# A change to a kernel

A Trainium2 kernel in Tile. Each change is traced through the code before it is run; then its result is given, and at the end why.

## The inputs

From the reference program:

~~~python
D_MODEL = 1024
BATCH = 1
SEQ = 512
DEPTH = 2
N_MEM = 256
HEAD_DIM = 64
MIX_WIDTH = 3 * D_MODEL // 4
MIX_HEADS = MIX_WIDTH // HEAD_DIM
MEM_HEADS = 4
MEM_WIDTH = MEM_HEADS * HEAD_DIM
NSA_KV_GROUPS = 4
NSA_GROUP_SIZE = MIX_HEADS // NSA_KV_GROUPS
KV_WIDTH = NSA_KV_GROUPS * HEAD_DIM
CMP_BLOCK = 32
CMP_STRIDE = 16
CMP_HIDDEN = 2 * HEAD_DIM
SEL_BLOCK = 64
SEL_TOPN = 16
WINDOW = 512
NSA_Q_BLOCK = 64
FORCE_SCORE = 1.0e4
NSA_IN = MIX_WIDTH + 6 * KV_WIDTH + 3 * MIX_HEADS + MEM_WIDTH
DECAY_LORA = 64
ICLR_LORA = 64
GATE_LORA = 160
RW_SHIFT = 3 * MIX_WIDTH + DECAY_LORA + ICLR_LORA + GATE_LORA
RW_IN = RW_SHIFT + MEM_WIDTH
GN_EPS = 64e-5
FFN_HIDDEN = -(-8 * D_MODEL // (3 * 256)) * 256
N_NSA = (DEPTH + 1) // 2
N_RWKV = DEPTH // 2
RMS_EPS = 1e-6
NEG_INF = -1e30
DEPTH_2 = 1
MEM_LEN = 256
D_MIX = D_MODEL
SSD_DIM = D_MIX // 2
SSD_HEAD_DIM = 64
SSD_HEADS = SSD_DIM // SSD_HEAD_DIM
SSD_GROUPS = 2
SSD_STATE = 64
CONV_K = 4
CHUNK = 128
SB_HEAD_DIM = 64
def setup_inputs(seed=0):
    out = dict(first_inputs(seed))
    for name, value in second_inputs(seed + 1).items():
        if name != "x":
            out[name + "_2"] = value
    return out
def setup_inputs(seed=0):
    import zlib
    import numpy as np
    out = dict(_drawn_inputs(seed))
    spreads = {}
    factors = {'norm_mem': 7.57,
     'rw_w2': 8.0,
     'rw_k_k': 2.924,
     'rw_lnx_b': 5.107,
     'norm_mix_g_2': 2.809,
     'conv_b_2': 4.397,
     'ssd_norm_g_2': 6.049,
     'sb_norm_g_2': 5.12,
     'norm_xa_g_2': 8.0,
     'norm_mem_g_2': 8.0,
     'norm_ff_g_2': 10.319,
     'final_g_2': 8.081}
    for name, (base, spread) in spreads.items():
        noise = np.random.default_rng([zlib.crc32(name.encode()), seed]).standard_normal(out[name].shape)
        drawn = base * np.exp(spread * noise) if base else spread * noise
        out[name] = __import__('jax').numpy.asarray(drawn.astype(out[name].dtype))
    for name, factor in factors.items():
        out[name] = (out[name] * factor).astype(out[name].dtype)
    return out
~~~

## The kernel

This version passes the check below. Parts that the changes do not touch are left out, as marked.

~~~python
from contextlib import ExitStack
import numpy as np
import concourse.bass as bass
import concourse.tile as tile
from concourse import mybir
from concourse._compat import with_exitstack
F32 = mybir.dt.float32
F32R = mybir.dt.float32r
AF = mybir.ActivationFunctionType
ALU = mybir.AluOpType
AX = mybir.AxisListType
PSUM = bass.MemoryType.PSUM
S = 512
D = 1024
KD = D // 128
FH = 2816
N_MEM = 256
# ... lines 18 to 25 left out
    return np.asarray(s, dtype=np.float32)
def head_order():
    return [(2 * gp + half) * 3 + r for gp in range(2) for r in range(3) for half in range(2)]
class Pack:
# ... lines 30 to 33 left out
    def dram(self, shape, make):
        name = f"in_{self.n}_dram"
        self.n += 1
        t = self.nc.dram_tensor(name, list(shape), F32, kind="ExternalInput").ap()
        self.jobs.append((name, tuple(shape), make))
        return t
    def arrays(self, inputs):
        out = {}
        for name, shape, make in self.jobs:
            a = np.ascontiguousarray(make(inputs))
            assert a.shape == shape and a.dtype == np.float32, (name, a.shape, shape, a.dtype)
            out[name] = a
        return out
class Kern:
    def __init__(self, ctx, tc, pack, out):
        self.ctx, self.tc, self.nc, self.pack, self.out = ctx, tc, tc.nc, pack, out
        ent = ctx.enter_context
        self.cp = ent(tc.tile_pool(name="consts", bufs=1))
        self.wp = ent(tc.tile_pool(name="weights", bufs=2))
        self.tp = ent(tc.tile_pool(name="tiles", bufs=1))
        self.sp = ent(tc.tile_pool(name="small", bufs=4))
# ... lines 55 to 61 stand in the diff
        return f"{s}_{self.count}"
    def t(self, tag, shape=(128, S), dtype=F32):
        return self.tp.tile(list(shape), dtype, name=self.uid(tag), tag=tag, bufs=self.bufs[tag])
    def small(self, shape, tag, bufs=4):
        pool = self.sp if tag in ("rcol", "rbc") else self.php
        return pool.tile(list(shape), F32, name=self.uid(tag), tag=tag, bufs=bufs)
    def ph(self, shape, tag, bufs=1, dtype=F32):
        return self.php.tile(list(shape), dtype, name=self.uid(tag), tag=tag, bufs=bufs)
    def const(self, shape):
        return self.cp.tile(list(shape), F32, name=self.uid("c"))
    def psum(self, tag="g", shape=(128, S)):
        if tag in ("g", "n"):
            return self.pp.tile(list(shape), F32, name=self.uid(tag), tag=tag, bufs={"g": 2, "n": 1}[tag])
        return self.phs.tile(list(shape), F32, name=self.uid(tag), tag=tag, bufs=self.phs_bufs[tag])
    def load_const(self, array):
        array = np.ascontiguousarray(array, np.float32)
        t = self.ph(array.shape, self.uid("const"))
        self.nc.gpsimd.dma_start(t, self.pack.dram(array.shape, lambda inputs: array))
        return t
    def load_vecs(self, specs):
        total = sum(n for _, n, _ in specs)
        t = self.const((128, total))
        fs = [f for _, _, f in specs]
        self.nc.scalar.dma_start(t, self.pack.dram((128, total), lambda inputs: np.concatenate(
            [f(inputs) for f in fs], axis=1)))
        at = 0
        self.v = {}
        for name, n, _ in specs:
            self.v[name] = t[:, at:at + n]
            at += n
    def stream(self, specs):
        nc = self.nc
        groups, cur = [], []
        for s in specs:
            if cur and sum(c[1] * c[2] for c in cur) + s[1] * s[2] > 2048:
                groups.append(cur)
                cur = []
            cur.append(s)
        if cur:
            groups.append(cur)
        for gr in groups:
            size = sum(c[1] * c[2] for c in gr)
            def make(inputs, gr=gr):
                parts = []
                for f, nk, ncol in gr:
                    a = f(inputs)
                    assert a.shape == (nk * 128, ncol), (a.shape, nk, ncol)
                    parts.append(a.reshape(nk, 128, ncol).transpose(1, 0, 2).reshape(128, nk * ncol))
                return np.concatenate(parts, axis=1)
            raw = self.wp.tile([128, 2048], F32, name=self.uid("wr"), tag="wr")
            nc.sync.dma_start(raw[:, :size], self.pack.dram((128, size), make))
            at = 0
            for _, nk, ncol in gr:
                n = nk * ncol
                hi = self.wp.tile([128, 1024], F32R, name=self.uid("wh"), tag="wh")
                lo = self.wp.tile([128, 1024], F32R, name=self.uid("wl"), tag="wl")
                r = raw[:, at:at + n]
                nc.scalar.activation(hi[:, :n], r, AF.Copy)
                nc.vector.tensor_tensor(lo[:, :n], r, hi[:, :n].bitcast(F32), op=ALU.subtract)
                at += n
                yield (hi[:, :n].rearrange("p (k c) -> p k c", k=nk),
                       lo[:, :n].rearrange("p (k c) -> p k c", k=nk))
    def mm3(self, out, a, b, start, stop):
        mm = self.nc.tensor.matmul
        mm(out, a[0], b[0], start=start, stop=False, skip_group_check=True)
        mm(out, a[0], b[1], start=False, stop=False, skip_group_check=True)
        mm(out, a[1], b[0], start=False, stop=stop, skip_group_check=True)
    def gemm(self, ws, count, xs, evac, n=S):
        nk = len(xs)
        for i in range(count):
            w = next(ws)
            ps = self.psum("g", (128, n))
            for k in range(nk):
                self.mm3(ps, (w[0][:, k, :], w[1][:, k, :]), xs[k], k == 0, k == nk - 1)
            evac(i, ps)
    def gemm_tok(self, ws, xs, evac, tag):
        pss = [self.psum("g" if i < 2 else tag) for i in range(4)]
        for k0 in range(0, KD, 2):
            w = next(ws)
            for i in range(4):
                tok = slice(i * 128, i * 128 + 128)
                for k in range(2):
                    x = xs[k0 + k]
                    self.mm3(pss[i], (x[0][:, tok], x[1][:, tok]), (w[0][:, k, :], w[1][:, k, :]),
# ... lines 146 to 148 left out
    def split(self, src, g=None, n=S, tag="h", dst=None):
        nc = self.nc
        hi, lo = dst or (self.t(tag, (128, n), F32R), self.t(tag, (128, n), F32R))
        if g is None:
            nc.scalar.activation(hi, src, AF.Copy)
            nc.vector.tensor_tensor(lo, src, hi.bitcast(F32), op=ALU.subtract)
        else:
            nc.scalar.activation(hi, src, AF.Copy, scale=g)
            nc.vector.scalar_tensor_tensor(lo, src, g, hi.bitcast(F32), op0=ALU.mult, op1=ALU.subtract)
        return hi, lo
    def sumsq(self, acc, k, src, n=S):
        nc = self.nc
        if k == 0:
            nc.scalar.activation(acc, src, AF.Square)
        else:
            sq = self.t("tmp", (128, n))
            nc.scalar.activation(sq, src, AF.Square)
            nc.gpsimd.tensor_tensor(acc, acc, sq, op=ALU.add)
    def rstd(self, acc, n, width, eps):
        nc = self.nc
        nt = n // 128
        ps = self.psum("n", (128, nt))
        for i in range(nt):
            nc.tensor.matmul(ps[:, i:i + 1], acc[:, i * 128:(i + 1) * 128], self.ones, start=True, stop=True)
        col = self.small((128, 4), "rcol")
        nc.vector.tensor_scalar(col[:, :nt], ps[:, :nt], 1.0 / width, eps, op0=ALU.mult, op1=ALU.add)
        nc.scalar.activation(col[:, :nt], col[:, :nt], AF.Sqrt)
        nc.vector.reciprocal(col[:, :nt], col[:, :nt])
        pb = self.psum("n", (128, n))
        for i in range(nt):
            nc.tensor.transpose(pb[:, i * 128:(i + 1) * 128], col[:, i:i + 1].to_broadcast([128, 128]), self.ident)
        bc = self.small((128, n), "rbc", 2)
        nc.scalar.activation(bc, pb, AF.Copy)
        return col, bc
    def norm(self, g, eps):
        acc = self.t("tmp")
        xs = [self.split(self.res[k], self.v[g][:, k:k + 1], tag="x") for k in range(KD)]
        for k in range(KD):
            self.sumsq(acc, k, self.res[k])
        return xs, *self.rstd(acc, S, D, eps)
    def mem_kv(self, ws, name, g, eps, heads, hd):
        nc = self.nc
        memT = self.pack.dram((128, KD, N_MEM), lambda I: I[name][0].T.reshape(KD, 128, N_MEM).transpose(1, 0, 2))
        acc = self.t("tmp", (128, N_MEM))
        xs = []
        raw = [self.t("x", (128, 2, N_MEM)) for _ in range(KD // 2)]
        for k in range(0, KD, 2):
            nc.scalar.dma_start(raw[k // 2], memT[:, k:k + 2, :])
        for k in range(KD):
            xs.append(self.split(raw[k // 2][:, k % 2], self.v[g][:, k:k + 1], n=N_MEM))
        for k in range(KD):
            self.sumsq(acc, k, raw[k // 2][:, k % 2], N_MEM)
        col, bc = self.rstd(acc, N_MEM, D, eps)
        kts = []
        def evac(i, ps):
            kt = self.wp.tile([128, N_MEM], F32, name=self.uid("mk"), tag="mk", bufs=4)
            nc.vector.tensor_tensor(kt, ps, bc, op=ALU.mult)
            kts.append(kt)
        self.gemm(ws, heads * hd // 128, xs, evac, n=N_MEM)
        width = heads * hd
        v = self.wp.tile([128, 2, heads, 128], F32, name=self.uid("mv"), tag="mv", bufs=1)
        if hd == 64:
            nc.gpsimd.memset(v, 0.0)
        pss = [self.psum("g", (128, width)) for _ in range(2)]
        nk = 1024 // width
        for k0 in range(0, KD, nk):
            w = next(ws)
            for i in range(2):
                for k in range(nk):
                    x = xs[k0 + k]
                    tok = slice(i * 128, (i + 1) * 128)
                    self.mm3(pss[i], (x[0][:, tok], x[1][:, tok]), (w[0][:, k, :], w[1][:, k, :]),
                             k0 + k == 0, k0 + k == KD - 1)
        for i in range(2):
            ps = pss[i].rearrange("p (h d) -> p h d", h=heads)
            if hd == 64:
                for half in range(2):
                    nc.scalar.activation(v[:, i, half::2, half * 64:half * 64 + 64], ps[:, half::2, :], AF.Copy,
                                         scale=col[:, i:i + 1])
            else:
                nc.scalar.activation(v[:, i], ps, AF.Copy, scale=col[:, i:i + 1])
        return kts, v
    def mem_kv_specs(self, fk, fv, width):
        specs = [(lambda I, c=c: fk(I)[:, c:c + 128], KD, 128) for c in range(0, width, 128)]
        nk = 1024 // width
        return specs + [(lambda I, k0=k0: fv(I)[k0 * 128:(k0 + nk) * 128], nk, width) for k0 in range(0, KD, nk)]
    def mem_attention(self, qs, kts, v, heads, hd, scale, ts, tp):
# ... lines 236 to 238 left out
        def scores(n):
            m, half = divmod(n, per)
            rows = slice(half * hd, half * hd + hd)
# ... lines 242 to 283 left out
    def nsa(self):
        nc = self.nc
        mm = nc.tensor.matmul
        kts, v = self.mem_kv(self.stream(self.mem_kv_specs(
            lambda I: I["w_mem_kv"][0][:, :256], lambda I: I["w_mem_kv"][0][:, 256:], 256)),
            "mem", "norm_mem_0", 1e-6, 4, 64)
        xs, col, bc = self.norm("norm1_0", 1e-6)
# ... lines 291 to 301 left out
        specs = [spec_cols(np.arange(base[n] + 128 * i, base[n] + 128 * i + 128)) for n in ("kc", "vc") for i in range(2)]
# ... lines 303 to 309 left out
        wo_specs = []
        perm = np.concatenate([heads_cols(order), np.arange(768, 1024)])
        for rows in (np.concatenate([perm[:384], perm[768:]]), perm[384:768]):
            for j in range(KD):
                wo_specs.append((lambda I, rows=rows, j=j: I["w_o"][0][rows, j * 128:(j + 1) * 128], len(rows) // 128, 128))
        ws = self.stream(specs)
        wo = self.stream(wo_specs)
# ... lines 317 to 336 left out
        for b in range(2):
# ... lines 338 to 342 left out
            def evac(i, ps):
                for half in range(2):
                    rows = slice(half * 64, half * 64 + 64)
# ... lines 346 to 351 left out
            ph = self.psum("pt", (128, 5, 31))
            for j in range(16):
                mm(ph, w1[:, j * 128:(j + 1) * 128], dup[:, :, 2 * j:2 * j + 481:16], start=(j == 0), stop=(j == 15))
            pb = self.small((128, 1), "posb")
# ... lines 356 to 376 left out
        gates = self.ph((128, 4, 36), "gates")
# ... lines 378 to 400 left out
        def evac_k(i, ps):
# ... lines 402 to 404 left out
            for half in range(2):
                rows = slice(half * 64, half * 64 + 64)
# ... lines 407 to 413 left out
        def evac_q(m, ps):
            q = q32[m] = self.t("tmp")
            nc.vector.scalar_tensor_tensor(q, ps, 0.125, bc, op0=ALU.mult, op1=ALU.mult)
            for half in range(2):
                rows, other = slice(half * 64, half * 64 + 64), slice(64 - half * 64, 128 - half * 64)
# ... lines 419 to 447 left out
        qm = []
        def evac_qm(i, ps):
# ... lines 450 to 453 left out
        mix, po, bias = {}, {}, {}
        def scores(n):
            m, half, b = n // 4, n // 2 % 2, n % 2
            gp, g = m // 3, 2 * (m // 3) + half
            rows = slice(half * 64, half * 64 + 64)
# ... lines 459 to 475 left out
        def values(n, pts, z):
# ... lines 477 to 485 left out
            for js in ((0,), (1,), (2, 3)):
# ... lines 487 to 495 left out
                for j in js:
                    n_ = S - 128 * j
                    mm(po[m][:, 128 * j:], vt[:, j, b * 4 + 2 * gp + half, :], t[:, where[j]:where[j] + n_],
                       start=False, stop=(n % 4 == 3 and j == 3), skip_group_check=True)
            if n % 4 == 3:
                mix[m] = self.split(po[m])
        nxt = scores(0)
        cross = self.mem_attention(qm, kts, v, 4, 64, 0.125, "s", "pt")
# ... lines 504 to 508 left out
        self.gemm(wo, KD, [mix[0], mix[1], mix[2]] + cross, self.add_res)
        self.gemm(wo, KD, [mix[3], mix[4], mix[5]], self.add_res)
    def rwkv(self):
        nc = self.nc
        mm = nc.tensor.matmul
        decay = float(np.exp(-0.5))
        W = lambda I: I["rw_w_in"][0]
        kts, mv = self.mem_kv(self.stream(self.mem_kv_specs(
            lambda I: I["w_mem_kv"][1][:, :256], lambda I: I["w_mem_kv"][1][:, 256:], 256)),
            "mem", "norm_mem_1", 1e-6, 4, 64)
        xs, col, bc = self.norm("norm1_1", 1e-6)
        def spec_cols(c0, n=128):
            def f(I):
                a = np.zeros((D, 128), np.float32)
                a[:, :n] = W(I)[:, c0:c0 + n]
                return a
            return (f, KD, 128)
        specs = [spec_cols(2304), spec_cols(2432), spec_cols(2560, 32)]
# ... lines 527 to 538 stand in the diff
        causal = self.load_const(np.where(own, sl < tl, sl <= tl))
        off1 = self.load_const((s_ // 32 == t_ // 32) & (s_ // 16 < t_ // 16))
        off2 = self.load_const(own & (s_ // 32 < t_ // 32))
        bd = self.load_const(own)
        headsel = self.load_const(sh == np.arange(2)[None, :])
        reset = self.load_const(np.broadcast_to(np.arange(256)[None, :] % 64 != 0, (128, 256)))
        mask16 = self.load_const((s_ // 16 == t_ // 16).reshape(128, 8, 16))
        unit16 = self.load_const(np.broadcast_to((np.arange(128)[:, None] % 16 == np.arange(16)[None, :])[:, None, :],
                                                 (128, 4, 16)))
        la, lg = self.ph((128, 768), "la"), self.ph((128, 2, 768), "lg")
        nc.gpsimd.dma_start(la, self.pack.dram((128, 768), lambda I: np.concatenate([I["rw_w2"][0], I["rw_a2"][0]])))
        nc.gpsimd.dma_start(lg[:, 0], self.pack.dram((128, 768), lambda I: I["rw_g2"][0][:128]))
        nc.gpsimd.dma_start(lg[:32, 1], self.pack.dram((32, 768), lambda I: I["rw_g2"][0][128:]))
        omm = self.ph((128, 21), "omm")
        nc.vector.tensor_scalar(omm, self.v["mu"], -1.0, 1.0, op0=ALU.mult, op1=ALU.add)
        half_w0, half_a0, half_ka, rest_ka = (self.ph((128, 6), n) for n in ("hw0", "ha0", "hka", "rka"))
        nc.vector.tensor_scalar(half_w0, self.v["w0"], 0.5, None, op0=ALU.mult)
        nc.vector.tensor_scalar(half_a0, self.v["a0"], 0.5, None, op0=ALU.mult)
        nc.vector.tensor_scalar(half_ka, self.v["k_a"], 0.5, None, op0=ALU.mult)
        nc.vector.tensor_scalar(rest_ka, self.v["k_a"], -0.5, 1.0, op0=ALU.mult, op1=ALU.add)
        def shifted(ps, c, tag):
            z = self.t("tmp")
            nc.vector.tensor_tensor(z, ps, bc, op=ALU.mult)
            o = self.t(tag)
            nc.scalar.activation(o, z, AF.Copy, scale=omm[:, c:c + 1])
            nc.vector.scalar_tensor_tensor(o[:, 1:], z[:, :S - 1], self.v["mu"][:, c:c + 1], o[:, 1:],
                                           op0=ALU.mult, op1=ALU.add)
            return o
        lora = [self.ph((128, S), "lora%d" % i) for i in range(3)]
        def evac_lora(i, ps):
            o = shifted(ps, 18 + i, "tmp")
            if i == 0:
                nc.scalar.activation(lora[0][:64], o[:64], AF.Tanh)
                nc.scalar.activation(lora[0][64:], o[64:], AF.Copy)
            else:
                nc.scalar.activation(lora[i], o, AF.Tanh, scale=0.5)
                nc.vector.tensor_scalar(lora[i], lora[i], 0.5, 0.5, op0=ALU.mult, op1=ALU.add)
# ... lines 576 to 583 stand in the diff
                nc.scalar.activation(sq, t, AF.Square, scale=self.v["k_k"][:, p:p + 1])
                pn = self.psum("n", (128, 8))
                for j in range(4):
                    mm(pn[:, 2 * j:2 * j + 2], sq[:, j * 128:(j + 1) * 128], headsel, start=True, stop=True)
                nc.vector.tensor_copy(inv[:, p, :], pn)
        def evac_qm(i, ps):
            qm.append(self.t("h"))
            nc.vector.tensor_tensor(qm[i], ps, bc, op=ALU.mult)
        def invert(ps_):
# ... lines 593 to 601 stand in the diff
        E1 = self.ph((128, 4, 65), "E1")
        nc.gpsimd.memset(E1[:, :, 0:1], 1.0)
        c4 = lambda t: t.rearrange("p (c x) -> p c x", x=64)
        wide = lambda t: t[:, None, :].to_broadcast([128, 4, 128])
        AR, et, bon, st = {}, {}, {}, {}
        Ys, mix = {}, {}
        def elementwise(n):
            p, q = divmod(n, 2)
            B, K, V = BKV[q]
            pc, cols = slice(128 * p, 128 * p + 128), slice(256 * q, 256 * q + 256)
            r, k, v = (rkv[p, i][:, cols] for i in range(3))
            vec = lambda t: t[:, p:p + 1]
            two = lambda: self.t("tmp", (128, 2, 256))
            alt = lambda: self.small((128, 2, 256), "rbc", 2)
            t1, t2, t3 = (alt(), alt(), two()) if n % 2 else (two(), two(), two())
            sg, L, a, kk, e2, k2 = t1[:, 0], t1[:, 1], t2[:, 0], t2[:, 1], t3[:, 0], t3[:, 1]
            ps = self.psum("g", (128, 256))
            mm(ps, la[:64, pc], lora[0][:64, cols], start=True, stop=True)
            nc.scalar.activation(sg, ps, AF.Tanh, scale=0.5, bias=vec(half_w0))
            nc.vector.tensor_scalar(sg, sg, 0.5, 0.5, op0=ALU.mult, op1=ALU.add)
            nc.vector.tensor_tensor_scan(L, reset, sg, 0.0, op0=ALU.mult, op1=ALU.add)
            nc.scalar.activation(E1[:, :, 1:], c4(L), AF.Exp, scale=-decay)
            nc.scalar.activation(e2, L, AF.Exp, scale=decay)
            ps = self.psum("g", (128, 256))
            mm(ps, la[64:, pc], lora[0][64:, cols], start=True, stop=True)
            nc.scalar.activation(a, ps, AF.Tanh, scale=0.5, bias=vec(half_a0))
            invw = kk.rearrange("p (h d) -> p h d", h=4)
            nc.gpsimd.tensor_copy(invw, inv[:, p, 4 * q:4 * q + 4, None].to_broadcast([128, 4, 64]))
            pb = self.psum("g", (128, 256))
            for i in range(2):
                nc.tensor.transpose(pb[:, i * 128:(i + 1) * 128], invw[:, 2 * i:2 * i + 2].rearrange("p h d -> p (h d)"),
                                    self.ident)
            nc.vector.scalar_tensor_tensor(kk, k, vec(self.v["k_k"]), pb, op0=ALU.mult, op1=ALU.mult)
            nc.vector.tensor_scalar(k2, a, vec(half_ka), vec(rest_ka), op0=ALU.mult, op1=ALU.add)
            nc.vector.tensor_tensor(k2, k2, k, op=ALU.mult)
            nc.vector.scalar_tensor_tensor(a, a, 1.0, kk, op0=ALU.add, op1=ALU.mult)
            A = AR[n] = self.ph((128, 4, 128), "AR", 4)
            e = et[n] = self.small((128, 4), "et")
            nc.vector.tensor_copy(e, E1[:, :, 64])
            for h in range(2):
                rows = slice(64 * h, 64 * h + 64)
                own_, other = slice(64 * h, 64 * h + 64), slice(64 - 64 * h, 128 - 64 * h)
                nc.vector.scalar_tensor_tensor(A[rows, :, own_], c4(kk[rows]), -1.0, E1[rows, :, 0:64],
                                               op0=ALU.mult, op1=ALU.mult)
                nc.vector.scalar_tensor_tensor(B[rows, :, own_], c4(a[rows]), 0.5, c4(e2[rows]),
                                               op0=ALU.mult, op1=ALU.mult)
                nc.gpsimd.tensor_tensor(K[rows, :, own_], c4(k2[rows]), c4(e2[rows]), op=ALU.mult)
                nc.vector.tensor_tensor(A[rows, :, other], c4(r[rows]), E1[rows, :, 1:], op=ALU.mult)
                nc.scalar.activation(V[rows, :, own_], c4(v[rows]), AF.Copy)
            nc.vector.scalar_tensor_tensor(sg, r, vec(self.v["r_k"]), k2, op0=ALU.mult, op1=ALU.mult)
            ps = self.psum("g", (128, 256))
            mm(ps, bd, sg, start=True, stop=True)
# ... lines 654 to 660 stand in the diff
                if rhs is None:
                    nc.tensor.transpose(ps[:, i], lhsT[:, i], self.ident)
                else:
                    mm(ps[:, i], lhsT[:, i], rhs[:, i], start=True, stop=True)
            return ps
# ... lines 666 to 677 stand in the diff
            d1 = self.dp.tile([8, 1024], F32, name=self.uid("d1"), tag="d1")
            xr = self.wp.tile([128, 1024], F32, name=self.uid("xr"), tag="wr")
# ... lines 680 to 686 stand in the diff
            nc.gpsimd.tensor_copy(acc, unit16)
            with self.tc.high_priority(offset=1000):
                for t in range(16):
                    if t:
                        nc.vector.tensor_tensor(acc[:, :, :t], e16[:, :, :t], xv[:, :, :t, t], op=ALU.mult)
                    nc.vector.tensor_reduce(e16[:, :, t], acc[:, :, :t + 1], axis=AX.X, op=ALU.add)
# ... lines 693 to 707 stand in the diff
            nc.vector.tensor_tensor(E, pe, E, op=ALU.add)
            nc.any.tensor_copy(Z, prod(X2, T))
            nc.vector.tensor_tensor(E, prod(Z, E), E, op=ALU.add)
            return E
        def chain(n, E):
            p, q = divmod(n, 2)
            MR, NR, Bt, Kt, Vt = forms[n]
            if q == 0:
                Ys[p] = self.ph((128, 8, 64), "Y", 2)
            Y = Ys[p]
            for i in range(4):
# ... lines 719 to 721 left out
                mm(wy, NR[:, i], Vt[:, i], start=True, stop=False, skip_group_check=True)
                if c:
                    mm(wy, AR[n][:, i], st[p], start=False, stop=False, skip_group_check=True)
                w, us = self.ph((128, 128), "W", 2), self.ph((128, 128), "U", 2)
                nc.vector.tensor_tensor(w, wy, bd, op=ALU.mult)
                mm(pu, E[:, i], w, start=False, stop=True, skip_group_check=True)
                nc.any.tensor_copy(us, pu)
                if c < 7:
                    pst = self.psum("p", (128, 128))
                    mm(pst, Kt[:, i], Vt[:, i], start=True, stop=False)
                    mm(pst, Bt[:, i], us, start=False, stop=True)
                    new = self.ph((128, 128), "S", 2)
                    if c == 0:
                        nc.vector.tensor_scalar(new, pst, et[n][:, i:i + 1], None, op0=ALU.mult)
                    else:
                        es = self.ph((128, 128), "eS", 2)
                        nc.gpsimd.tensor_scalar(es, st[p], et[n][:, i:i + 1], None, op0=ALU.mult)
                        nc.vector.scalar_tensor_tensor(new, pst, et[n][:, i:i + 1], es, op0=ALU.mult, op1=ALU.add)
                    st[p] = new
                mm(wy, MR[:, i], us, start=False, stop=True, skip_group_check=True)
                nc.any.tensor_copy(Y[64:, c, :], wy[64:, :64])
                nc.any.tensor_copy(Y[:64, c, :], wy[:64, 64:])
        def final(p):
            Y = Ys[p]
            mean, var = self.small((128, 8), "gnm"), self.small((128, 8), "gnv")
            b64 = lambda t_: t_[:, :, None].to_broadcast([128, 8, 64])
# ... lines 748 to 754 stand in the diff
            nc.scalar.activation(var, var, AF.Sqrt)
            nc.vector.reciprocal(var, var)
            nc.vector.tensor_tensor(Y, Y, b64(var), op=ALU.mult)
            o8, o = ysq, ysq.rearrange("p c x -> p (c x)")
            for q in range(2):
                ps = self.psum("b", (64, 4, 128))
                for i in range(4):
                    nc.tensor.transpose(ps[:, i], Y[:, 4 * q + i, :], self.ident)
                for h in range(2):
                    nc.any.tensor_copy(o8[64 * h:64 * h + 64, 4 * q:4 * q + 4, :], ps[:, :, 64 - 64 * h:128 - 64 * h])
            nc.scalar.activation(o, o, AF.Identity, scale=self.v["lnx_w"][:, p:p + 1], bias=self.v["lnx_b"][:, p:p + 1])
            nc.gpsimd.tensor_tensor(o, o, bon[p], op=ALU.add)
            pc = slice(128 * p, 128 * p + 128)
            ps = self.psum("g")
# ... lines 769 to 781 stand in the diff
                diag[n + 2] = diagonal(n + 2)
            chain(n, ready[n])
            if n < 11:
# ... lines 785 to 793 stand in the diff
        xs, col, bc = self.norm("norm_mix", 1e-5)
        W = lambda I: I["w_in_2"][0]
        q0 = 1288
        def cols_(c0):
# ... lines 798 to 800 left out
        def dt_cols(I):
            a = np.zeros((D, 128), np.float32)
            a[:, 0:8] = a[:, 32:40] = W(I)[:, 1280:1288]
            return a
        specs = toks(q0 + 1024) + [cols_(512 + 128 * i) for i in (4, 5, 0, 1, 2, 3)] + toks(0) + [(dt_cols, KD, 128)]
        for m in range(4):
            specs += [cols_(q0 + 512 * j + 128 * m) for j in range(2)]
        ws = self.stream(specs)
        wo = self.stream([(lambda I, j=j, k=k: I["w_out_2"][0][k * 512:k * 512 + 512, j * 128:(j + 1) * 128], 4, 128)
                          for k in range(2) for j in range(KD)])
        s_, t_ = np.arange(128)[:, None], np.arange(128)[None, :]
# ... lines 812 to 815 left out
        dskip = self.ph((128, S), "dskip")
        nc.gpsimd.dma_start(dskip, self.pack.dram((128, S), lambda I: np.broadcast_to(
            np.repeat(I["d_skip_2"][0], 64), (128, S))))
        vt = self.ph((128, 4, 8, 128), "vt")
        nc.gpsimd.memset(vt, 0.0)
        def evac_v(i, ps):
            pr = ps.rearrange("p (h d) -> p h d", h=8)
            for half in range(2):
                nc.scalar.activation(vt[:, i, half::2, half * 64:half * 64 + 64], pr[:, half::2, :], AF.Copy,
                                     scale=col[:, i:i + 1])
        self.gemm_tok(ws, xs, evac_v, "s")
        conv = {}
        def evac_conv(n, ps):
            i = (4, 5, 0, 1, 2, 3)[n]
            x = self.t("tmp")
            y = conv[i] = self.t("h")
            nc.vector.tensor_tensor(x, ps, bc, op=ALU.mult)
            cw = lambda k: self.v["conv_w"][:, 6 * k + i:6 * k + i + 1]
            nc.scalar.activation(y, x, AF.Identity, scale=cw(3), bias=self.v["conv_b"][:, i:i + 1])
            for sh in (1, 2, 3):
                nc.vector.scalar_tensor_tensor(y[:, sh:], x[:, :S - sh], cw(3 - sh), y[:, sh:], op0=ALU.mult, op1=ALU.add)
# ... lines 837 to 870 left out
        def stick(m, half):
            q, k = qk[m, 0], qk[m, 1]
            rows = slice(half * 64, half * 64 + 64)
# ... lines 874 to 904 left out
        st = [self.ph((128, S), "st%d" % i) for i in range(2)]
# ... lines 906 to 909 left out
        def ssd(c):
# ... lines 911 to 946 left out
            if c < 3:
# ... lines 948 to 952 left out
                pb = self.psum("d", (128, 128))
# ... lines 954 to 974 left out
            sq = self.t("x")
# ... lines 976 to 1005 left out
        acc = self.t("tmp")
        for m in range(4):
            self.sumsq(acc, m, osb[m])
        _, obc = self.rstd(acc, S, 512, 1e-5)
# ... lines 1010 to 1014 left out
    def cross(self):
        nc = self.nc
        kts, v = self.mem_kv(self.stream(self.mem_kv_specs(
            lambda I: I["w_xk_2"][0], lambda I: I["w_xv_2"][0], 512)), "mem_2", "norm_mem2", 1e-5, 4, 128)
        xs, _, bc = self.norm("norm_xa", 1e-5)
        specs = [(lambda I, j=j: I["w_xq_2"][0][:, j * 128:j * 128 + 128], KD, 128) for j in range(4)]
        specs += [(lambda I, j=j: I["w_xo_2"][0][:, j * 128:j * 128 + 128], 4, 128) for j in range(KD)]
        ws = self.stream(specs)
# ... lines 1023 to 1029 left out
    def mlp(self):
        nc = self.nc
        xs, _, bc = self.norm("norm_ff", 1e-5)
        specs = []
# ... lines 1034 to 1038 left out
        ws = self.stream(specs)
# ... lines 1040 to 1048 left out
    def scale_res(self, g, eps, out=None):
        nc = self.nc
        acc = self.t("tmp")
        for k in range(KD):
            self.sumsq(acc, k, self.res[k])
        _, bc = self.rstd(acc, S, D, eps)
# ... lines 1055 to 1057 left out
    def swiglu(self, layer):
        nc = self.nc
        xs, _, bc = self.norm(f"norm2_{layer}", 1e-6)
        parts = [(0, 8), (8, 8), (16, 6)]
        specs = []
# ... lines 1063 to 1069 left out
        ws = self.stream(specs)
# ... lines 1071 to 1084 left out
    def add_res(self, j, ps):
        self.nc.vector.tensor_tensor(self.res[j], ps, self.res[j], op=ALU.add)
    def setup(self):
        nc = self.nc
        cols = lambda a: np.asarray(a).reshape(-1, 128).T
        specs = []
        for i in range(2):
            for nm in ("norm1", "norm2", "norm_mem"):
                specs.append((f"{nm}_{i}", KD, lambda I, nm=nm, i=i: cols(I[nm][i])))
        order = head_order()
        def gate_b(I):
            a = np.zeros((128, 1), np.float32)
            a[:36, 0] = np.concatenate([I["nsa_gate_b"][0][12 * b + np.array(order)] for b in range(3)])
            return a
        specs.append(("gate_b", 1, gate_b))
# ... lines 1100 to 1103 left out
        specs.append(("mu", 21, mu))
        for nm in ("w0", "a0", "k_k", "k_a", "r_k", "lnx_w", "lnx_b"):
            specs.append((nm, 6, lambda I, nm=nm: cols(I["rw_" + nm][0])))
        for nm, src in (("final_norm", "final_norm"), ("norm_mix", "norm_mix_g_2"), ("norm_xa", "norm_xa_g_2"),
                        ("norm_mem2", "norm_mem_g_2"), ("norm_ff", "norm_ff_g_2"), ("final_g", "final_g_2")):
            specs.append((nm, KD, lambda I, src=src: cols(I[src])))
        specs.append(("ssd_g", 4, lambda I: cols(I["ssd_norm_g_2"][0])))
        specs.append(("sb_g", 4, lambda I: cols(I["sb_norm_g_2"][0])))
        specs.append(("conv_w", 24, lambda I: cols(I["conv_w_2"][0])))
        specs.append(("conv_b", 6, lambda I: cols(I["conv_b_2"][0])))
        def at(rows, key):
            def f(I):
                a = np.zeros((128, 1), np.float32)
                for r in rows:
# ... lines 1118 to 1120 left out
        specs.append(("dt_bias", 1, at((0, 32), "dt_bias_2")))
        specs.append(("a_log", 1, at((32,), "a_log_2")))
        specs.append(("a_sign", 1, lambda I: np.where(np.arange(128)[:, None] < 32, 1.0, -1.0).astype(np.float32)))
        self.load_vecs(specs)
        self.ident = self.load_const(np.eye(128))
        self.ones = self.const((128, 1))
        nc.vector.memset(self.ones, 1.0)
# ... lines 1128 to 1134 stand in the diff
        for k in range(KD):
            self.nc.sync.dma_start(self.out[:, k, :], self.res[k])
def body(ctx, tc, pack, out, stages=None):
    K = Kern(ctx, tc, pack, out)
    run = lambda s: stages is None or s in stages
    K.setup()
    def phase(name, f, **bufs):
        if run(name):
            with tc.tile_pool(name=name, bufs=1) as K.php, \
                    tc.tile_pool(name=name + "_psum", bufs=1, space=PSUM) as K.phs:
                K.phs_bufs = bufs
                f()
    phase("nsa", K.nsa, s=3, pt=2)
    if run("ffn0"):
        K.swiglu(0)
    phase("rwkv", K.rwkv, b=2, c=2, p=1)
    if run("ffn1"):
        K.swiglu(1)
    if run("fn"):
        K.scale_res("final_norm", 1e-6)
    phase("hybrid", K.hybrid, s=3, d=2)
    phase("xa", K.cross, s=3, pt=2)
    if run("mlp"):
        K.mlp()
    if run("out"):
        K.scale_res("final_g", 1e-5)
    K.finish()
# ... lines 1162 to 1164 left out
def kernel(**inputs):
# ... lines 1166 to 1169 left out
    out = nc.dram_tensor("out_0_dram", [128, KD, S], F32, kind="ExternalOutput").ap()
# ... lines 1171 to 1175 left out
    return np.ascontiguousarray(got.transpose(1, 0, 2).reshape(1, D, S).transpose(0, 2, 1))
~~~

## The check

Each version is built for the chip and then run in the instruction-level simulator with its race detector on. The run must end, and the outputs must be finite and agree with the reference within bounds. A version can fail by a data race, a semaphore race, a deadlock, NaN or inf, wrong values, a read of memory that it has not written, or a refusal by the build. The simulator fills memory that was never written with NaN and refuses most reads of bytes that still belong to an earlier tile. Tile gives a tile its slot at its first write; tiles of one tag take their slots in the order in which the code first writes them, while other ready work may be reordered; a deadlock over slots is found when the kernel is built. The race detector takes semaphore waits and drains, with what follows from them, as order. Queue order serves between TensorE's matmuls and transposes, except in the row-tile case below; on another engine it does not order a compute instruction's write after an earlier compute instruction's read, whatever the distance. It also counts as data races, when nothing orders them, two engines on one PSUM bank and 32-partition quadrant, reads included; two matmuls from different row tiles of one tiling mode into one bank and quadrant; and two Pool instructions in which different Q7 cores both read or both write the same 16 partitions, the cores being counted from each operand's start partition. A wait on an engine's compute instruction covers its earlier compute instructions. Most reads of SBUF or PSUM bytes last written under another tensor's name are refused, padding included.

## Change 1, to the kernel above

~~~diff
--- before.py
+++ after.py
@@ -55,7 +55,7 @@
         self.dp = ent(tc.tile_pool(name="scratch", bufs=2, space=bass.MemoryType.DRAM))
         self.pp = ent(tc.tile_pool(name="psum", bufs=1, space=PSUM))
         self.php = self.cp
-        self.bufs = {"x": 16, "h": 24, "tmp": 4}
+        self.bufs = {"x": 16, "h": 24, "tmp": 4, "res": 8}
         self.count = 0
     def uid(self, s):
         self.count += 1
@@ -527,12 +527,17 @@
         for p in range(6):
             specs += [spec_cols(768 * j + 128 * p) for j in range(3)]
         specs += [spec_cols(2592), spec_cols(2720)]
-        wo_specs = []
-        for rows in (np.concatenate([np.arange(384), np.arange(768, 1024)]), np.arange(384, 768)):
+        for rows in (np.concatenate([np.arange(384), np.arange(768, 1024)]), np.arange(384, 640)):
             for j in range(KD):
-                wo_specs.append((lambda I, rows=rows, j=j: I["w_o"][1][rows, j * 128:(j + 1) * 128], len(rows) // 128, 128))
+                specs.append((lambda I, rows=rows, j=j: I["w_o"][1][rows, j * 128:(j + 1) * 128], len(rows) // 128, 128))
+        specs.append((lambda I: I["w_o"][1][640:768].reshape(128, KD, 128).transpose(1, 0, 2).reshape(D, 128), KD, 128))
         ws = self.stream(specs)
-        wo = self.stream(wo_specs)
+        PLACE = {n: "h" if n < 7 or n > 9 else "x" for n in range(12)}
+        PLACE_BK = {n: "res" if n < 9 else "x" for n in range(12)}
+        KEYS_AT, QM_AT, CROSS_AT, RES_AT, WO_AT = {0: 3, 2: 4, 4: 5}, 4, 6, 8, 9
+        saved = self.dp.tile([128, KD, S], F32, name=self.uid("saved"), tag="saved", bufs=1)
+        for k in range(KD):
+            nc.sync.dma_start(saved[:, k], self.res[k])
         s_, t_ = np.arange(128)[:, None], np.arange(128)[None, :]
         sh, th, sl, tl = s_ // 64, t_ // 64, s_ % 64, t_ % 64
         own = sh == th
@@ -576,8 +581,7 @@
         self.gemm(ws, 3, xs, evac_lora)
         rkv, qm = {}, []
         inv = self.ph((128, 6, 8), "inv")
-        def evac_rkv(n, ps):
-            p, i = divmod(n, 3)
+        def evac_rkv(p, i, ps):
             t = rkv[p, i] = shifted(ps, 6 * i + p, "h")
             if i == 1:
                 sq = self.t("tmp")
@@ -593,9 +597,9 @@
             nc.scalar.activation(inv[:, ps_], inv[:, ps_], AF.Sqrt)
             nc.vector.tensor_scalar(inv[:, ps_], inv[:, ps_], 1e-12, None, op0=ALU.max)
             nc.vector.reciprocal(inv[:, ps_], inv[:, ps_])
-        self.gemm(ws, 18, xs, evac_rkv)
-        self.gemm(ws, 2, xs, evac_qm)
-        invert(slice(0, 6))
+        def keys(p):
+            self.gemm(ws, 3, xs, lambda i, ps: evac_rkv(p, i, ps))
+            invert(p)
         BKV = [[self.ph((128, 4, 128), n + str(i)) for n in "BKV"] for i in range(2)]
         for t in BKV[0] + BKV[1]:
             nc.gpsimd.memset(t, 0.0)
@@ -654,7 +658,7 @@
             if q == 0:
                 bon[p] = self.ph((128, S), "bon", 3)
             nc.vector.tensor_tensor(bon[p][:, cols], ps, v, op=ALU.mult)
-        x4 = lambda: self.t("x", (128, 4, 128))
+        x4 = lambda n: self.t(PLACE[n], (128, 4, 128))
         def prod(lhsT, rhs, tag="b"):
             ps = self.psum(tag, (128, 4, 128))
             for i in range(4):
@@ -666,12 +670,11 @@
         forms = {}
         def diagonal(n):
             B, K, V = BKV[n % 2]
-            MR, NR, Vt = x4(), x4(), x4()
-            tag = ("wh", "wl")[n % 2]
-            BK = self.wp.tile([128, 2, 4, 128], F32, name=self.uid("bk"), tag=tag)
-            forms[n] = MR, NR, BK[:, 0], BK[:, 1], Vt
+            MR, NR, Vt = x4(n), x4(n), x4(n)
+            Bt, Kt = (self.t(PLACE_BK[n], (128, 4, 128)) for _ in range(2))
+            forms[n] = MR, NR, Bt, Kt, Vt
             nc.vector.tensor_tensor(MR, prod(B, AR[n], "n"), wide(causal), op=ALU.mult)
-            blk, xc = self.t("x", (128, 4, 8, 16)), self.ph((128, 4, 16), "xc")
+            blk, xc = self.t(PLACE[n], (128, 4, 8, 16)), self.ph((128, 4, 16), "xc")
             nc.gpsimd.tensor_tensor(blk, MR.rearrange("p c (b t) -> p c b t", b=8),
                                     mask16[:, None, :, :].to_broadcast([128, 4, 8, 16]), op=ALU.mult)
             nc.vector.tensor_reduce(xc, blk.rearrange("p c b t -> p c t b"), axis=AX.X, op=ALU.add)
@@ -680,7 +683,7 @@
             nc.sync.dma_start(d1.rearrange("b (j x) -> (b j) x", j=16), xc.rearrange("p c t -> p (c t)"))
             nc.sync.dma_start(xr, d1[:, None, :].to_broadcast([8, 16, 1024]))
             nc.vector.tensor_tensor(NR, prod(K, AR[n], "n"), wide(causal), op=ALU.mult)
-            for src, dst in ((B, BK[:, 0]), (K, BK[:, 1]), (V, Vt)):
+            for src, dst in ((B, Bt), (K, Kt), (V, Vt)):
                 nc.any.tensor_copy(dst, prod(src, None, "n"))
             xv = xr.rearrange("p (j c t) -> p c j t", j=16, c=4)
             e16, acc = self.ph((128, 4, 16), "e16", 2), self.ph((128, 4, 16), "t16", 2)
@@ -693,15 +696,15 @@
             return e16
         def blocks(n, e16):
             MR = forms[n][0]
-            E, T, Z = x4(), x4(), x4()
+            E, T, Z = x4(n), x4(n), x4(n)
             nc.vector.tensor_tensor(E.rearrange("p c (b t) -> p c b t", b=8),
                                     e16[:, :, None, :].to_broadcast([128, 4, 8, 16]),
                                     mask16[:, None, :, :].to_broadcast([128, 4, 8, 16]), op=ALU.mult)
-            X1 = x4()
+            X1 = x4(n)
             nc.gpsimd.tensor_tensor(X1, MR, wide(off1), op=ALU.mult)
             nc.any.tensor_copy(T, prod(E, None))
             nc.any.tensor_copy(Z, prod(X1, T))
-            X2 = x4()
+            X2 = x4(n)
             nc.gpsimd.tensor_tensor(X2, MR, wide(off2), op=ALU.mult)
             pt, pe = prod(E, Z), prod(Z, E)
             nc.vector.tensor_tensor(T, pt, T, op=ALU.add)
@@ -748,7 +751,7 @@
             nc.vector.tensor_reduce(mean, Y, axis=AX.X, op=ALU.add)
             nc.vector.tensor_scalar(mean, mean, 1.0 / 64, None, op0=ALU.mult)
             nc.vector.tensor_tensor(Y, Y, b64(mean), op=ALU.subtract)
-            ysq = self.ph((128, 8, 64), "fin")
+            ysq = self.t("h", (128, 8, 64))
             nc.scalar.activation(ysq, Y, AF.Square)
             nc.vector.tensor_reduce(var, ysq, axis=AX.X, op=ALU.add)
             nc.vector.tensor_scalar(var, var, 1.0 / 64, 64e-5, op0=ALU.mult, op1=ALU.add)
@@ -769,13 +772,17 @@
             mm(ps, lg[:, 0, pc], lora[1], start=True, stop=False)
             mm(ps, lg[:32, 1, pc], lora[2][:32], start=False, stop=True)
             nc.vector.tensor_tensor(o, ps, o, op=ALU.mult)
-            mix[p] = self.split(o)
+            mix[p] = o
+        def output(count, mixes):
+            self.gemm(ws, count, [self.split(m) if not isinstance(m, tuple) else m for m in mixes], self.add_res)
+        keys(0)
         elementwise(0)
         diag = {0: diagonal(0)}
-        cross = self.mem_attention(qm, kts, mv, 4, 64, 0.125, "b", "c")
+        keys(1)
         elementwise(1)
         diag[1] = diagonal(1)
         ready = {0: blocks(0, diag[0])}
+        keys(2)
         for n in range(12):
             if n < 10:
                 elementwise(n + 2)
@@ -785,9 +792,26 @@
                 ready[n + 1] = blocks(n + 1, diag[n + 1])
             if n and n % 2 == 0:
                 final(n // 2 - 1)
+            if n in KEYS_AT:
+                keys(KEYS_AT[n])
+            if n == QM_AT:
+                self.gemm(ws, 2, xs, evac_qm)
+            if n == CROSS_AT:
+                cross = self.mem_attention(qm, kts, mv, 4, 64, 0.125, "b", "c")
+            if n == RES_AT:
+                self.res = [self.t("res") for _ in range(KD)]
+                for k in range(KD):
+                    nc.sync.dma_start(self.res[k], saved[:, k])
+            if n == WO_AT:
+                output(KD, [mix[0], mix[1], mix[2]] + cross)
+        output(KD, [mix[3], mix[4]])
         final(5)
-        self.gemm(wo, KD, [mix[0], mix[1], mix[2]] + cross, self.add_res)
-        self.gemm(wo, KD, [mix[3], mix[4], mix[5]], self.add_res)
+        hi, lo = self.split(mix[5])
+        w = next(ws)
+        for j in range(KD):
+            ps = self.psum("g")
+            self.mm3(ps, (w[0][:, j], w[1][:, j]), (hi, lo), True, True)
+            self.add_res(j, ps)
     def hybrid(self):
         nc = self.nc
         mm = nc.tensor.matmul
@@ -1128,7 +1152,7 @@
         xT = self.pack.dram((128, KD, S), lambda I: I["x"][0].T.reshape(KD, 128, S).transpose(1, 0, 2))
         self.res = []
         for k in range(KD):
-            r = self.const((128, S))
+            r = self.t("res")
             nc.gpsimd.dma_start(r, xT[:, k, :])
             self.res.append(r)
     def finish(self):
~~~

### Trace

1. The hunks, in order.
- `bufs` gains tag "res", 8 slots of [128, 512] fp32.
- `wo_specs` merges into `specs`: 8 specs of 5 row-chunks, 8 of 2, and one spec for rows 640:768. The residual is copied to the DRAM tile `saved`.
- `evac_rkv` takes `(p, i)` directly.
- The 18-column and 2-column gemms give way to `keys(p)`, a gemm of 3 plus `invert(p)`, using "g", "n", "h", "tmp", "wr", "wh", "wl" and `bc`.
- `x4(n)` picks "h" or "x" through `PLACE`.
- `Bt`, `Kt` move from "wh"/"wl" to "res" or "x"; `blk` follows `PLACE`.
- `blocks` tiles follow `PLACE`.
- `ysq` moves to "h".
- `mix[p]` stays unsplit; `keys(0..2)` interleave with the prologue; `cross` leaves it.
- The loop gains `keys`, the `qm` gemm, `cross`, the residual reload and `output`; the tail handles `mix[5]`.
- `setup` places the residual in "res".

2. Does the single stream `ws` hand out weights in the order consumed? Specs 0-2 are lora, 3-20 keys, 21-22 qm, 23-30, 31-38 and 39 the output projection. Consumption runs lora, keys 0, 1, 2, then 3 at n=0, 4 at n=2, 5 at n=4, qm after `keys(5)` at n=4, eight specs at n=9, eight after the loop, one at the end. Row counts agree: 640 rows against `mix[0..2]` plus `cross`, rows 384:640 against `mix[3]`, `mix[4]`. The last spec reshapes to `w[p, j, c] = w_o[640+p, 128j+c]`, the lhsT that column block j needs. `elementwise(2p)` reads `rkv[p]`: p=3 at n=4, p=5 at n=8, each after its `keys`. The pairing is right.

3. Tag "wr", 2 slots, now shared by `raw` and `xr` at once. Groups of 2048 columns pair specs (8,9), (14,15) and (22,23: 1024+640), so one `raw` stays live across diagonals, the last from n=4 to n=9. Each `xr` is released at the end of its own 16-step loop, which needs nothing later in the program. One remaining slot suffices.

4. Tag "res". The eight old tiles are released after `norm` and `nc.sync.dma_start(saved[:, k], self.res[k])`. `Bt`, `Kt` of n live from `diagonal(n)` to `chain(n)`, three pairs at most, 6 of 8. The last pair in "res" is n=8, read by `chain(8)`, which stands ahead of the reload in trip 8. All eight slots are then free, and `saved` is written under its own name before it is read back.

5. Tag "x", 16 slots, all held by `xs` until the qm gemm at n=4. The first new user is `diagonal(7)` at n=5. Live counts: 3 at n=5, peak 10 at n=6, 12 at n=7, 11 at n=8. What `mem_attention` takes from "x" lies in lines left out; 7 tiles are live there.

6. Tag "h", 24 slots. A diagonal keeps 3, `blocks` peaks at 4 and keeps `E`, `chain` frees 4, an odd `elementwise` frees 3. The prologue ends at 13. Trip 0 peaks at 16 and ends at 16; trip 2 ends at 17; trip 4 reaches 15 after `final(1)`, 18 after `keys(5)`, 20 after qm; trip 6 has 11 before `cross`; trip 9 peaks near 19 in the splits. The printed lines stay under 24.

7. Which other tiles now live longer? `bc` does. It comes from `rstd`: `bc = self.small((128, n), "rbc", 2)`, a tag with two slots in `self.sp`. It is read in `shifted` by `nc.vector.tensor_tensor(z, ps, bc, op=ALU.mult)` and in `evac_qm`. Before the change both gemms stood ahead of `elementwise(0)`, so `bc` was dead there. Now its last reader is the qm gemm at n=4.

8. Who else takes "rbc" in that span? In `elementwise`: `alt = lambda: self.small((128, 2, 256), "rbc", 2)` and `t1, t2, t3 = (alt(), alt(), two()) if n % 2 else ...`. For `elementwise(1)` in the prologue, slot A holds `bc`. `t1` is first written by the Tanh into `sg` and takes slot B, long since released by the `bc` of `mem_kv`. `t2` is first written as `a` or `invw` and needs a third slot.

9. Can `t1` be released before `t2` is written? Late in the function `sg = t1[:, 0]` is written again by `scalar_tensor_tensor(sg, r, vec(self.v["r_k"]), k2, ...)` and read by `mm(ps, bd, sg, ...)`. `k2` comes from `tensor_scalar(k2, a, vec(half_ka), vec(rest_ka), ...)`, and `a` is `t2[:, 0]`. So the last use of `t1` depends on a write into `t2`; both must hold slots together.

10. Can `bc` be released early by reordering `keys(2..5)` and qm ahead? Their outputs are "h" tiles (`shifted(ps, 6 * i + p, "h")`), and tiles of one tag are first written in code order. `MR` of `diagonal(1)` is an "h" tile written before those of `keys(2)`, by `tensor_tensor(MR, prod(B, AR[n], "n"), ...)`. `AR[1]` and `B` are computed from `kk` and `a`, both in `t2`. The "g" tag gives the same chain: `pb` of `elementwise(1)` is written by a transpose of `invw` in `t2`, before any `ps` of `keys(2)`, and the read of `bc` in `shifted` needs that `ps`. The cycle closes: `t2` needs `bc` or `t1` released, `t1` needs `t2`, and the remaining readers of `bc` need `t2`.

11. Remaining places. "tmp" has 4 slots; `keys` takes `z` and `sq` briefly between `elementwise` calls, whose tiles end within the call. `invert(p)` works on `inv[:, p]`, [128, 8], written by `tensor_copy(inv[:, p, :], pn)` in the same `keys`. The PSUM tags "b" and "c" carry no printed tile across the point where `cross` now stands; the allocation of `wy` and `pu` is left out. SBUF does not grow: the residual's 16 KiB move from the const pool to "res", and "fin" goes. The new DMAs are fp32 to fp32 between SBUF and DRAM, legal on the sync queue.

12. Forecast. The weight order, the shapes and the tags "wr", "res", "x", "h" and "tmp" hold up. The fault is the tag "rbc": three tiles must be live in two slots at `elementwise(1)`, on every schedule, and again at `elementwise(3)` and `elementwise(5)`. A deadlock over slots is found when the kernel is built, so it should be met before any run, and the version should fail as a deadlock.

Verdict before the run: it deadlocks (chance of passing: 3 in 100).

### Result

The version deadlocked.

~~~text
DeadlockException: Deadlock detected!
Tile p_1364_6653 (needed by I-6654, InstMatmult from kernel.py::734) is waiting for a slot of tag 'p' of pool 'rwkv_psum' (bufs=1); all of that tag's slots are held by p_1359_6637.
Tile c_1367_6663 (needed by I-6664, InstMatmult from kernel.py::725) is waiting for a slot of tag 'c' of pool 'rwkv_psum' (bufs=2); all of that tag's slots are held by c_1356_6630, c_1361_6645.
Tile t16_1433_6942 (needed by I-6943, InstTensorCopy from kernel.py::690) is waiting for a slot of tag 't16' of pool 'rwkv' (bufs=2); all of that tag's slots are held by t16_1299_6321, t16_1354_6596.
Tile e16_1353_6595 (needed by I-6598, InstTensorReduce from kernel.py::695) is waiting for a slot of tag 'e16' of pool 'rwkv' (bufs=2); all of that tag's slots are held by e16_1254_6088, e16_1298_6320.
Tile rbc_1276_6240 (needed by I-6252, InstTensorCopy from kernel.py::633) is waiting for a slot of tag 'rbc' of pool 'small' (bufs=2); all of that tag's slots are held by rbc_1159_5719, rbc_1275_6239.
If the tiles on a line above must be live at the same time, raise bufs= for their tag or give some of them another tag.
  line 1196, in kernel: with tile.TileContext(nc) as tc:
~~~

## Trying a fix

Steps 7 to 10 found it: line 633 cannot write rbc_1276, `t2` of `elementwise(1)`, because rbc_1159 is the long-lived `bc` and rbc_1275 is `t1`, filling both slots. `bc` needs storage outside "rbc"; the rwkv pool can reuse the 2 KiB that "fin" gave up.

~~~diff
--- before.py
+++ after.py
@@ -517,5 +517,7 @@
             lambda I: I["w_mem_kv"][1][:, :256], lambda I: I["w_mem_kv"][1][:, 256:], 256)),
             "mem", "norm_mem_1", 1e-6, 4, 64)
-        xs, col, bc = self.norm("norm1_1", 1e-6)
+        xs, col, norm_bc = self.norm("norm1_1", 1e-6)
+        bc = self.ph((128, S), "norm_bc")
+        nc.vector.tensor_copy(bc, norm_bc)
         def spec_cols(c0, n=128):
             def f(I):
~~~

The copy is the last reader of the "rbc" tile, so that slot is free before `elementwise(1)` needs two, and likewise at n=3 and n=5. The new tile takes 2 KiB per partition, the size of the removed "fin", so the phase's total matches the passing kernel. The printed counts stay below 24 for "h" and at most 16 for "x". The remaining risk is what the left-out `mem_attention` lines take beside seven live "x" tiles. Chance of passing: 80 in 100.

The patched version passed the check.

The pass bears out that the long hold of `bc` on an "rbc" slot was the fault: with the values in `norm_bc`, the "rbc" slot is released after the copy. This cures the fault, for the check, since the build stops before any chip is reached, and the patched version was not run on one. It keeps the whole change and gives up one vector copy and the 2 KiB that "fin" freed. Three "rbc" slots at both calls might also serve; that was not run.

## Why change 1 failed

A tile that waits for a slot cannot be written until a holder is released, and a holder is released only after its last use. Here both holders' last uses depend on the waiting tile. The rule that tiles of one tag are first written in code order comes from the check, and the two slots come from the code. In the passing kernel the gemms that read `bc` all stood before `elementwise(0)`, so its slot was free in time.

On a chip. The build stops while the instructions are being ordered, so no program exists and nothing reaches a chip.

The trace in hindsight. Steps 7 to 10 decided the case and hold. The message settles step 8's open choice, "`a` or `invw`": the waiting instruction is the tensor copy, so `invw`. Steps 5, 6 and 11 rest in part on left-out lines, of `mem_attention` and of the allocation of `wy` and `pu`; the patched version passed, so no second fault showed there.

To carry over. When a change moves the readers of a tile later in a Tile kernel, find every other tile of that tile's tag, including scratch tiles that borrow it, and count those live over the new span against `bufs`. Where they exceed it, check whether every holder's last use depends, directly or through the waits of other tiles, on the tile that is waiting for a slot. If one holder can be released without it, the tile only waits.
